# A change to a kernel

A Trainium2 kernel in raw Bass. Each change is traced through the code before it is run; then its result is given, and at the end why.

## The inputs

From the reference program:

~~~python
D_MODEL = 1024
BATCH = 1
SEQ = 512
DEPTH = 2
DEC_BATCH = 8
DEC_SEQ = 16
PAST_LEN = 512
CHUNK = 64
N_AB = (DEPTH + 1) // 2
N_ATT = DEPTH // 2
D_A = D_MODEL // 2
HEAD_A = 64
H_A = D_A // HEAD_A
DECAY_LORA = 64
AAA_LORA = 64
GATE_LORA = 128
A_COLS = 3 * D_A + DECAY_LORA + AAA_LORA + GATE_LORA
LNX_EPS = 64e-5
D_B = D_MODEL - D_A
GROUP_CH = 16
N_GROUPS = D_B // GROUP_CH
P_STATE = 64
AB_COLS = A_COLS + D_B
HEAD_DIM = 64
N_HEADS = D_MODEL // HEAD_DIM
N_KV = 4
GQ = N_HEADS // N_KV
WINDOW = 128
WIN_CHUNKS = WINDOW // CHUNK
WIN_BUF = min(WINDOW, PAST_LEN)
QKV_COLS = (N_HEADS + 2 * N_KV) * HEAD_DIM
SCALE = HEAD_DIM ** -0.5
D_FF = 4 * D_MODEL
RMS_EPS = 1e-6
kernel_name = 'hybrid_rwkv7_s5_swa_stream_step'
~~~

The reference program's inputs, by name, type and shape:

~~~text
x_prompt: float32 [1, 512, 1024]
x_sample: float32 [8, 16, 1024]
state_rwkv: float32 [1, 8, 8, 64, 64]
state_shift: float32 [1, 8, 1792]
state_ssm_re: float32 [1, 8, 32, 64]
state_ssm_im: float32 [1, 8, 32, 64]
cache_k: float32 [1, 8, 128, 4, 64]
cache_v: float32 [1, 8, 128, 4, 64]
norm_mix: float32 [2, 1024]
norm_ffn: float32 [2, 1024]
ab_w_in: float32 [1, 1024, 2304]
ab_mu: float32 [1, 1792]
rwkv_w0: float32 [1, 512]
rwkv_w2: float32 [1, 64, 512]
rwkv_a0: float32 [1, 512]
rwkv_a2: float32 [1, 64, 512]
rwkv_g2: float32 [1, 128, 512]
rwkv_k_k: float32 [1, 512]
rwkv_k_a: float32 [1, 512]
rwkv_r_k: float32 [1, 8, 64]
rwkv_lnx_w: float32 [1, 512]
rwkv_lnx_b: float32 [1, 512]
s5_lam_re: float32 [1, 32, 64]
s5_lam_im: float32 [1, 32, 64]
s5_log_dt: float32 [1, 32]
s5_b_re: float32 [1, 32, 64, 16]
s5_b_im: float32 [1, 32, 64, 16]
s5_c_re: float32 [1, 32, 16, 64]
s5_c_im: float32 [1, 32, 16, 64]
s5_d: float32 [1, 512]
s5_w_glu: float32 [1, 512, 512]
ab_w_out: float32 [1, 1024, 1024]
att_w_qkv: float32 [1, 1024, 1536]
att_q_norm: float32 [1, 64]
att_k_norm: float32 [1, 64]
att_sinks: float32 [1, 16]
att_w_out: float32 [1, 1024, 1024]
ffn_w1: float32 [2, 1024, 4096]
ffn_w2: float32 [2, 4096, 1024]
~~~

## The kernel

This version passes the check below. Parts that the changes do not touch are left out, as marked.

~~~python
from contextlib import ExitStack
import concourse.bass as bass
from concourse import mybir
F32 = mybir.dt.float32
F32R = mybir.dt.float32r
ALU = mybir.AluOpType
ACT = mybir.ActivationFunctionType
AX = mybir.AxisListType
P = 128
D = 1024
KT = D // P
NP_TOK, NB, ST = 512, 8, 16
T = NP_TOK + NB * ST
HALF = T // 2
# ... lines 15 to 39 left out
IN_TILES = [12, 13, 14, 15, 16, 17, 0, 1, 4, 5, 8, 9, 2, 3, 6, 7, 10, 11]
# ... lines 41 to 50 left out
C_L1, C_U1, C_LV = C_I64 + 64, C_I64 + 128, C_I64 + 192
C_ROW = C_LV + 5 * 64
# ... lines 53 to 56 left out
def hybrid_step(nc, xT, w, prm, cst, shift, w2a2, g2, wglu, bc5, h05, s0, ckT, cv, cko, cvo,
                y, o_shift, o_srw, o_prw, o_s5p, o_s5s, o_kv, o_ck, o_cv):
    with ExitStack() as ctx:
        def sb(name, shape, dt=F32, c=ctx):
            return c.enter_context(nc.sbuf_tensor(name, shape, dt))
        PS = ctx.enter_context(nc.psum_tensor("PS", [P, 8, 512], F32))
# ... lines 63 to 65 left out
        CS = sb("CS", [P, CST_COLS])
# ... lines 67 to 72 left out
        with ExitStack() as c0:
            GM = sb("GM", [P, 5 * 512], F32, c0)
            TT = sb("TT", [P, 5 * 256], F32, c0)
# ... lines 76 to 85 left out
        XHB, XLB = HH[:, 0:KT], HH[:, KT:2 * KT]
        with ExitStack() as c3:
            with ExitStack() as c10:
# ... lines 89 to 94 left out
                XM = sb("XM", [P, 5 * 128], F32, c10)
# ... lines 96 to 116 left out
            with ExitStack() as c5:
# ... lines 118 to 121 left out
                TP = sb("TP", [P, 5, T], F32, c5)
# ... lines 123 to 183 left out
        I64 = CS[:, C_I64:C_I64 + 64]
# ... lines 185 to 189 left out
        def half_mask(at):
            return CS[:, at:at + 64]
# ... lines 192 to 195 left out
        def sem(name):
            return ctx.enter_context(nc.semaphore(name))
# ... lines 198 to 234 left out
        lx_done, xm_ready, lt_done = sem("lx_done"), sem("xm_ready"), sem("lt_done")
        tt_first, tt_ready = sem("tt_first"), sem("tt_ready")
        au_done, au_ready, ro_done, o0_ready = (sem("au_done"), sem("au_ready"), sem("ro_done"),
                                                          sem("o0_ready"))
        um_ready, gh_done, gh_ready = sem("um_ready"), sem("gh_done"), sem("gh_ready")
        shifted, rate_ready, bo_ready = sem("shifted"), sem("rate_ready"), sem("bo_ready")
        gs_done, gs_ready, se_done, se_ready = sem("gs_done"), sem("gs_ready"), sem("se_done"), sem("se_ready")
        st_done, st_ready = sem("st_done"), sem("st_ready")
        oo_done, o_ready, ln_sum, ln_sq, ln_sd, ab_out = (sem("oo_done"), sem("o_ready"), sem("ln_sum"),
                                                          sem("ln_sq"), sem("ln_sd"), sem("ab_out"))
        qk_inv, qk_spread = sem("qk_inv"), sem("qk_spread")
        qk_sq, qk_sum, qk_rms, qk_ready = sem("qk_sq"), sem("qk_sum"), sem("qk_rms"), sem("qk_ready")
        v_pad, kd_ready, cache_in, vw_tr, vw_ready = (sem("v_pad"), sem("kd_ready"), sem("cache_in"), sem("vw_tr"),
                                                      sem("vw_ready"))
        qs_ready, ks_ready, ks_in = sem("qs_ready"), sem("ks_ready"), sem("ks_in")
        x_spilled = sem("x_spilled")
        sc_done, sm_sub, sm_exp, sm_p = sem("sc_done"), sem("sm_sub"), sem("sm_exp"), sem("sm_p")
        pt_tr, pt_ready, pv_done, o_hi, o_lo = sem("pt_tr"), sem("pt_ready"), sem("pv_done"), sem("o_hi"), sem("o_lo")
        stored = sem("stored")
        AO = N_IN + N_OUT + 4 * N_FF + N_QKV
        block = ctx.enter_context(nc.Block())
        def sequencer(eng, s):
            n = [0]
            def o(ins):
                n[0] += 1
                ins.then_inc(s, 1)
                eng.wait_ge(s, n[0])
            return o
        stages, at = {}, 0
        for name, n in (("in", N_IN), ("out", N_OUT), ("up00", N_FF), ("dn00", N_FF), ("up01", N_FF), ("dn01", N_FF),
                        ("qkv", N_QKV), ("ao", N_OUT), ("up10", N_FF), ("dn10", N_FF), ("up11", N_FF), ("dn11", N_FF)):
            stages[name] = (at, n)
            at += n
        assert at == SLOTS
        def unit0(name):
            return 2 * stages[name][0]
        def end_unit(name):
            return 2 * sum(stages[name])
        NORM_UNIT = {1: lambda k: unit0("out") + k + 1, 2: lambda k: unit0("dn01") + 2 * k + 2,
                     3: lambda k: unit0("ao") + k + 1}
        NORM_AT = {0: 0, 1: 2, 2: 3, 3: 4}
        GROUPS = [(0, 1), (2, 3), (4,)]
        BANK = [0, 2, 4]
        LEVELS = [5, 5, 3]
        LV_PAIR = sum(LEVELS)
        TOK_ORDER, TOK_BANK = [4, 0, 1, 2, 3], [4, 5, 4, 5, 4]
        NST = NCH - 1
        def place(t):
            return (t // 2, t % 2, 2) if t < 4 else (2, 0, 1)
        def gm_at(t, hh, a):
            g, i, n = place(t)
            return 1024 * g + 256 * (hh * n + i) + 64 * a
        def tt_at(t, a, hh):
            g, i, n = place(t)
            return 512 * g + 256 * i + 128 * a + 64 * hh
# ... lines 290 to 295 stand in the diff
        def group_banks(g, at):
            n = len(GROUPS[g])
            return PS[:, BANK[g]:BANK[g] + 2, at:at + 64 * n].rearrange("p c (i k) -> p i c k", k=64)
        def wa_bank(p, low):
            return 4 if p == 0 else 6
        LN_AT = 272
        def kk_at(p):
            return 0 if p == 0 else 256
        def kk_back_bank(p):
            return 4 if p == 0 else 6
        def bonus_bank(p):
            return 2 if p == 0 else 6
        def ln_bank(p):
            return 4 if p == NPAIR - 1 else 6
        def active(l):
            return [g for g in range(3) if LEVELS[g] > l]
        def lvn(p, l, g):
            return p * LV_PAIR + sum(len(active(m)) for m in range(l)) + active(l).index(g)
        @block.sync
        def _(sp):
            sp.dma_start(PR[:, :], prm).then_inc(params_in, 16)
            sp.dma_start(X[:, 0], xT[:, 0]).then_inc(x_in[0], 16)
            sp.dma_start(WR[:, 0], w[0]).then_inc(w_in[0], 16)
            for k in range(1, KT):
                sp.dma_start(X[:, k], xT[:, k]).then_inc(x_in[k], 16)
            sp.dma_start(CS[:, 0:2 * P], cst[:, 0:2 * P]).then_inc(ones_in, 16)
            sp.dma_start(WR[:, 1], w[1]).then_inc(w_in[1], 16)
            sp.dma_start(CS[:, 2 * P:C_RST], cst[:, 2 * P:C_RST]).then_inc(cst_in, 16)
            def load(i):
                for r in range(2):
                    sp.wait_ge(w_split, 4 * i + (2 * r - 2))
                    sp.dma_start(WR[:, r], w[bass.ds(2 * i + r, 1)].rearrange("a p c -> p (a c)")).then_inc(w_in[r], 16)
            def load_in(n):
                sp.wait_ge(w_split, 2 * n - 2)
                sp.dma_start(WR[:, n % 2], w[n]).then_inc(w_in[n % 2], 16)
            def toeplitz(j5):
                sp.wait_ge(gs5_evac, j5 + 1)
                sp.dma_start(GD[j5], GS5).then_inc(gd_out, 16)
                sp.wait_ge(gd_out, 16 * (j5 + 1))
                if j5 > 0:
                    sp.wait_ge(y5_done, j5)
                rows = GD[j5].rearrange("(g c) x -> c g x", c=16)
                for n in range(L5):
                    sp.dma_start(TOE[16 * (7 - n):16 * (8 - n), :, 16 * n:P], rows[:, :, 0:P - 16 * n]).then_inc(toe_in, 16)
            load_in(2)
            load_in(3)
            load_in(4)
            load_in(5)
            toeplitz(0)
            load_in(6)
            load_in(7)
# ... lines 347 to 375 left out
        @block.gpsimd
        def _(pool):
# ... lines 378 to 388 left out
            def mix(tile, dst):
# ... lines 390 to 393 left out
                o(gt(dst, dst, prm_col("mu", tile).broadcast_to((P, T)), M))
                gt(dst[:, 0:NP_TOK], dst[:, 0:NP_TOK], Z[:, tile, 1:1 + NP_TOK], A)
                return gt(ds_, ds_, zp[:, :, 1:1 + ST], A)
            def masked(a, src):
                four = (P, 4, 2, 64)
                return gt(TM3[:, a].rearrange("p b (h k) -> p b h k", h=2), src.unsqueeze(1).broadcast_to(four),
                          ROWM.unsqueeze(2).unsqueeze(3).broadcast_to(four), M).then_inc(um_ready, 1)
# ... lines 401 to 431 left out
        @block.tensor
        def _(pe):
# ... lines 434 to 446 left out
            def slot_as_ready(name, xh, xl, kt, wait, order, L=None):
# ... lines 448 to 456 left out
                for n, k in enumerate(order):
# ... lines 458 to 477 left out
            def slot(name, i, u, xh, xl, kt, first=None, between=None):
# ... lines 479 to 483 left out
                for j in range(2):
                    bank = first[j] if first else 2 * j
                    if name == "in" and i == 2:
                        pe.wait_ge(unit_evac, j + 1)
                    elif bank < 4:
                        pe.wait_ge(unit_evac, 2 * i + (2 * s0 + j - 1))
                    if bank == 4:
                        pe.wait_ge(rms_ready, 1)
                    for h in (range(2) if kt == KT else [j]):
                        out = PS[:, bank + (h if kt == KT else 0), 0:HALF]
# ... lines 494 to 570 left out
            def halves(bank, a, x):
                for h in range(2):
                    last = mm(PS[:, bank + h, 0:HALF], a, x[:, h * HALF:(h + 1) * HALF], start=True, stop=True)
# ... lines 574 to 593 left out
            for j5, at in enumerate(((10, 21), (13, 15), (15, 15), (17, 6))):
                for j in range(4):
                    S5_AT[at[0], at[1] + 9 * j] = (s5_y, j5, j)
            S5_AT[LORA_AT[0]], S5_AT[LORA_AT[1]] = (wa, 0, 0), (wa, 0, 1)
            def beside(i):
                def part(n):
                    at = (2 * i + (n - 1) // 48, (n - 1) % 48 + 1)
                    if at in S5_AT:
                        step, *what = S5_AT[at]
# ... lines 603 to 643 left out
                pe.wait_ge(bonus_in, p + 1)
                if p > 0:
                    pe.wait_ge(b_ready, p + 1)
                else:
                    pe.wait_ge(unit_evac, 2 * N_IN)
                if p > 0:
                    pe.wait_ge(*((glu_tanh, 2) if p == 1 else (ab_out, p - 1)))
                halves(bonus_bank(p), BD, BO[p % 3]).then_inc(bonus_sum, 1)
            QUADS = [(c, hh) for c in range(2) for hh in range(2)]
            def half(x):
                return slice(64 * x, 64 * x + 64)
            def chain(p, c):
                pe.wait_ge(st_ready, p * NCH + c)
                if c == 1:
                    pe.wait_ge(o0_ready, p + 1)
                for hh in range(2):
                    last = mm(PS[half(hh), 6, (c % 2) * CH:(c % 2 + 1) * CH], GH[half(hh), 0, c], SG[half(hh), c], start=True, stop=True)
                last.then_inc(st_done, 1)
            def outputs(p):
                pe.wait_ge(st_ready, (p + 1) * NCH)
                pe.wait_ge(se_ready, p + 1)
                if p + 1 < NPAIR:
                    pe.wait_ge(glu_tanh, 2 * p + 4)
                for c in range(NCH):
                    for hh in range(2):
                        mm(PS[half(hh), 6 + c // 5, (c % 5) * CH:(c % 5 + 1) * CH], SG[half(hh), c],
                           RT(p)[half(hh), c * CH:(c + 1) * CH], start=True, stop=True)
                for s in range(NB):
                    a = NP_TOK + s * ST
                    for hh in range(2):
                        last = mm(PS[half(hh), 7, a - HALF:a - HALF + ST], S0[half(hh), s], RT(p)[half(hh), a:a + ST],
                                  start=True, stop=True)
                last.then_inc(oo_done, 1)
            def by_token(p, i):
                t = TOK_ORDER[i]
                cols, b = slice(t * P, (t + 1) * P), TOK_BANK[i]
                if i >= 2:
                    pe.wait_ge(tok_ready, 5 * p + i - 1)
                tr(PS[:, b, 0:P], BETA[:, cols], IDN)
                tr(PS[:, b, P:2 * P], KAPPA(p)[:, cols], IDN)
                tr(PS[:, b, 2 * P:3 * P], RKV[:, 2, cols], IDN)
                tr(PS[:, b, 3 * P:4 * P], ARS[p % 2][:, t, 0], IDN).then_inc(tr_done, 1)
            def gram(p, g):
                n = len(GROUPS[g])
                for i, t in enumerate(GROUPS[g]):
                    for a, x in enumerate((BETA, KAPPA(p))):
                        for c, hh in QUADS:
                            at, tok = 256 * i + P * a, slice(t * P + 64 * c, t * P + 64 * c + 64)
                            last = mm(PS[half(c), BANK[g] + hh, at:at + P], x[half(hh), tok], ARS[p % 2][half(hh), t, :, half(c)],
                                      start=True, stop=True)
# ... lines 694 to 705 stand in the diff
                if p > 0:
                    pe.wait_ge(o_ready, p)
                else:
                    pe.wait_ge(g_out, 4)
                for t in range(5):
                    for hh in range(2):
                        at, gm = P * (t % 4) + 64 * hh, gm_at(t, hh, 2)
                        for c in range(2):
                            last = mm(PS[half(c), 6 + t // 4, at:at + 64], GM[half(c), gm:gm + 64], TOK[half(c), t, 2, half(hh)],
                                      start=True, stop=True)
                last.then_inc(u0_done, 1)
            def level_x(p, l):
                for g in active(l):
                    pe.wait_ge(*((tt_first, 3 * p + g + 1) if l == 0 else (tt_ready, lvn(p, l - 1, g) + 1)))
                    for i, t in enumerate(GROUPS[g]):
# ... lines 721 to 744 stand in the diff
                pe.wait_ge(u0_ready, p + 1)
                for i, t in enumerate(GROUPS[g]):
                    for hh in range(2):
                        at, t1 = 256 * i + P * hh, tt_at(t, 1, hh)
                        for c in range(2):
                            last = mm(PS[half(c), BANK[g], at:at + P], TT[half(c), t1:t1 + 64], TOK[half(c), t, 3:5, half(hh)],
                                      start=True, stop=True)
                last.then_inc(au_done, 1)
            def reads(p, g):
                for i, t in enumerate(GROUPS[g]):
                    for c, hh in QUADS:
                        br = gm_at(t, hh, 1)
                        mm(PS[half(hh), BANK[g] + c, 64 * i:64 * i + 64], AU[half(c), t, hh, 0], GM[half(c), br:br + 64],
                           start=True, stop=True)
            def tile_gh(p, g):
                pe.wait_ge(au_ready, 3 * p + g + 2)
                reads(p, g)
                for i, t in enumerate(GROUPS[g]):
                    at, ah = 256 + 64 * i, 384 + 64 * i
                    for c, hh in QUADS:
                        mm(PS[half(hh), BANK[g] + c, at:at + 64], AU[half(c), t, hh, 0], TOK[half(c), t, 0, half(hh)],
                           start=True, stop=True)
                    for c, hh in QUADS:
                        mm(PS[half(hh), BANK[g] + c, ah:ah + 64], TOK[half(c), t, 0, half(hh)], AU[half(c), t, hh, 1],
                           start=True, stop=False)
                    for c, hh in QUADS:
                        last = mm(PS[half(hh), BANK[g] + c, ah:ah + 64], TOK[half(c), t, 1, half(hh)], TOK[half(c), t, 2, half(hh)],
                                  start=False, stop=True)
                last.then_inc(gh_done, 1)
            def outputs_in(p):
                pe.wait_ge(*((bonus_ready, p + 2) if p + 1 < NPAIR else (ab_out, p)))
                for t in range(5):
                    for c, hh in QUADS:
                        br = gm_at(t, hh, 1)
                        mm(PS[half(hh), 6 + c, 64 * t:64 * t + 64], AU[half(c), t, hh, 1], GM[half(c), br:br + 64],
                           start=True, stop=False)
                    for c, hh in QUADS:
                        kr = gm_at(t, hh, 3)
                        last = mm(PS[half(hh), 6 + c, 64 * t:64 * t + 64], TOK[half(c), t, 2, half(hh)],
                                  GM[half(c), kr:kr + 64], start=False, stop=True)
                last.then_inc(ro_done, 1)
            def sample_g(p):
                pe.wait_ge(au_ready, 3 * p + 1)
                if p + 1 < NPAIR:
                    pe.wait_ge(kk_norm, p + 2)
                if p > 0:
                    pe.wait_ge(ln_sd, p)
                reads(p, 2)
                pe.wait_ge(um_ready, 3 * p + 1)
                for c, hh in QUADS:
# ... lines 795 to 931 left out
            def query_sums(p):
                pe.wait_ge(qk_sq, 2 * p + 4)
                for m in range(2):
                    for t in range(5):
                        at = 10 * m + 2 * t
                        last = mm(PS[:, 2, at:at + 2], SC[:, m, t * P:(t + 1) * P], BD[:, 0:P:64], start=True, stop=True)
# ... lines 938 to 1099 left out
        @block.scalar
        def _(act):
            o = sequencer(act, act_seq)
            fn = nc.scalar.activation
            def halves(bank):
                return PS[:, bank:bank + 2, 0:HALF]
            def h2(ap):
                return ap.rearrange("p (h t) -> p h t", h=2)
            def norm(L, n):
                xh = XHB if L == 0 else XH
                for k in range(KT):
# ... lines 1111 to 1117 left out
                    fn(xh[:, k], X[:, k], ACT.Copy, scale=prm_col("g", 8 * L + k)).then_inc(xn_hi, 1)
# ... lines 1119 to 1146 left out
            def transposed_powers(j5):
                for ri in range(2):
# ... lines 1149 to 1151 left out
                    fn(M1[:, ri].rearrange("p j c -> p (j c)"), PS[:, 4 + ri, :], ACT.Copy).then_inc(m1_ready, 1)
            def inputs_apart(j5):
# ... lines 1154 to 1156 left out
                for g in range(2):
                    q = slice(64 * g, 64 * g + 64)
                    last = fn(BBP[q, :, :, 16 * g:16 * g + 16], BB[q, :, 4 * j5:4 * j5 + 4], ACT.Copy)
                last.then_inc(bbp_ready, 1)
            def ends(j5):
# ... lines 1162 to 1165 left out
                fn(RHO[:, :, 1:NCP], S5[:, 10, 4 * j5:4 * j5 + 4].unsqueeze(2).broadcast_to((P, 4, NCP - 1)), ACT.Copy)
                for ri in range(2):
                    act.wait_ge(xs_done, 2 * j5 + ri + 1)
                    fn(XS[:, ri].rearrange("p j c -> p (j c)"), PS[:, 4 + ri, 0:4 * NC5], ACT.Copy).then_inc(xs_evac, 1)
# ... lines 1170 to 1184 left out
            def low_ranks():
# ... lines 1186 to 1188 left out
                fn(TL[:, 1], TL[:, 1], ACT.Copy, bias=0.5, scale=0.5).then_inc(lora_act, 1)
# ... lines 1190 to 1204 left out
                gelu_tanh(0)
                inputs_apart(2)
                u_in(3)
                transposed_powers(2)
                ends(2)
                gelu_square(1)
                gelu_tanh(1)
                transposed_powers(3)
                ends(3)
                inputs_apart(3)
                gelu_square(2)
                gelu_tanh(2)
                act.dma_start(W2[:, :], w2a2).then_inc(lora_w_in, 16)
                act.dma_start(RST, cst[:, C_RST:CST_COLS]).then_inc(rst_in, 16)
                act.wait_ge(hs_ready, 4)
                act.dma_start(o_s5p, HE[:, :, :]).then_inc(stored, 16)
                act.dma_start(o_s5s, HB[:, :, 2]).then_inc(stored, 16)
                low_ranks()
                squares(0)
                low_rank(0, 0)
                low_rank(0, 1)
                decays(0)
                kk_root(0)
                gelu_square(3)
                gelu_tanh(3)
                act.wait_ge(zl_ready, 1)
                act.dma_start(o_shift, ZL[:, :, :]).then_inc(stored, 16)
            def glu(j, h):
                act.wait_ge(glu_done, 2 * j + h + 1)
                fn(GO[j][:, h * HALF:(h + 1) * HALF], PS[:, 7, 0:HALF], ACT.Tanh, scale=0.25).then_inc(glu_tanh, 1)
            def squares(p):
                act.wait_ge(mixed, 2 * p + 2)
                if p == 0:
                    act.wait_ge(stored, 16 * 4)
                else:
                    act.wait_ge(feat_ready, p)
                fn(TP[:, 4], RKV[:, 1], ACT.Square, scale=prm_col("k_k", p)).then_inc(kk_sq, 1)
            def low_rank(p, low):
                act.wait_ge(wa_done, 2 * p + low + 1)
                fn(h2(TP[:, 2 + low]), halves(wa_bank(p, low)), ACT.Tanh, bias=HP[:, 4 * low + p:4 * low + p + 1],
                   scale=0.5).then_inc(wa_act, 1)
            def kk_root(p):
                act.wait_ge(kk_sum, p + 1)
                fn(KN[:, 0:10], PS[:, 5, kk_at(p):kk_at(p) + 10], ACT.Sqrt).then_inc(kk_norm, 1)
            def decays(p):
                act.wait_ge(cs_ready, p + 1)
                fn(TP[:, 0], TP[:, 0], ACT.Exp)
                o(fn(TP[:, 2], TP[:, 1], ACT.Exp))
                fn(TP[:, 1], TP[:, 1], ACT.Exp, scale=-1.0).then_inc(decay_exp, 1)
            def level_t(p, l):
                for g in active(l):
                    n = len(GROUPS[g])
                    act.wait_ge(lt_done, lvn(p, l, g) + 1)
                    tf, ps = TT[:, 512 * g:512 * g + 256 * n], PS[:, BANK[g] + 1, 0:256 * n]
                    if l + 1 == LEVELS[g]:
                        tf = tf.rearrange("p (i a k) -> p i a k", a=2, k=P)[:, :, 1]
                        ps = ps.rearrange("p (i a k) -> p i a k", a=2, k=P)[:, :, 1]
                    fn(tf, ps, ACT.Copy).then_inc(tt_ready, 1)
            def tile_u0(p):
                act.wait_ge(u0_done, p + 1)
                fn(TOK[:, 0:4, 4], PS[:, 6, :].rearrange("p (i k) -> p i k", i=4), ACT.Copy)
                fn(TOK[:, 4, 4], PS[:, 7, 0:P], ACT.Copy).then_inc(u0_ready, 1)
            def tile_au(p, at, g):
                t0, n = GROUPS[g][0], len(GROUPS[g])
                act.wait_ge(au_done, 3 * p + at + 1)
                fn(AU[:, t0:t0 + n].rearrange("p i h a k -> p (i h a k)"), PS[:, BANK[g], 0:256 * n],
                   ACT.Copy).then_inc(au_ready, 1)
            def tile_o0(p):
                act.wait_ge(ro_done, p + 1)
                fn(O0.rearrange("p (i c k) -> p i c k", c=2, k=64), PS[:, 6:8, 0:HALF].rearrange("p c (i k) -> p i c k", k=64),
                   ACT.Copy).then_inc(o0_ready, 1)
            def finish_center(p):
                act.wait_ge(ln_sum, 3 * p + 1)
                fn(h2(LC(p)), halves(ln_bank(p)), ACT.Copy)
                fn(h2(LO(p)), halves(ln_bank(p)), ACT.Square).then_inc(ln_sq, 1)
            def rate_in(p):
                act.wait_ge(wa_act, 2 * p + 1)
                fn(TP[:, 0], TP[:, 2], ACT.Copy, bias=-0.5 * EXPM05, scale=-0.5 * EXPM05).then_inc(rate_ready, 1)
            def bonus_bias(p):
                act.wait_ge(bonus_ready, p + 1)
                fn(BO[p % 3], BO[p % 3], ACT.Identity, bias=prm_col("lnb", p)).then_inc(bo_ready, 1)
            def mix_shift(tile, dst):
                ds_ = dst[:, NP_TOK:T].rearrange("p (b t) -> p b t", b=NB)
                zp = Z[:, tile, 1 + NP_TOK:ZW].rearrange("p (b t) -> p b t", b=NB)
                fn(dst[:, 0:NP_TOK], Z[:, tile, 0:NP_TOK], ACT.Copy, scale=prm_col("mu", tile))
                fn(ds_, zp[:, :, 0:ST], ACT.Copy, scale=prm_col("mu", tile)).then_inc(shifted, 1)
            def next_keys(p):
                act.wait_ge(bk_ready, 2 * p)
                mix_shift(4 + p, RKV[:, 1])
            def next_reads(p):
                act.wait_ge(feat_ready, p)
                mix_shift(p, RKV[:, 0])
            def next_values(p):
                act.wait_ge(tr_done, 5 * p)
                act.wait_ge(bonus_ready, p)
                mix_shift(8 + p, RKV[:, 2])
            def finish_sd(p):
                act.wait_ge(ln_sum, 3 * p + 2)
                fn(KN[:, 10:20], PS[:, 5, LN_AT:LN_AT + 10], ACT.Sqrt, bias=prm_col("eps_ln"), scale=1.0 / 64).then_inc(ln_sd, 1)
            def state_out(p):
                act.wait_ge(st_ready, (p + 1) * NCH)
                act.dma_start(o_prw[p], SG[:, NCH]).then_inc(prw_stored, 16)
            def tiles(p):
                nxt, prev = p + 1 < NPAIR, p > 0
                if p == 0:
                    act.wait_ge(y5_done, 4)
                    act.dma_start(G2[:, :], g2).then_inc(g2_in, 16)
                for i, t in enumerate(TOK_ORDER):
                    act.wait_ge(tr_done, 5 * p + i + 1)
                    fn(TOK[:, t, 0:4].rearrange("p a c -> p (a c)"), PS[:, TOK_BANK[i], :], ACT.Copy).then_inc(tok_ready, 1)
                    if nxt and i == 1:
# ... lines 1316 to 1371 left out
            def ab_high(k):
                if k < 4:
                    act.wait_ge(ab_out, k + 1)
                    fn(XHB[:, k], Z[:, k, 0:T], ACT.Copy).then_inc(xn_hi, 1)
                else:
                    act.wait_ge(glu_out, k - 3)
                    fn(prompt_cols(XHB[:, k]), GO5[k - 4][:, :, 0:NCP], ACT.Copy, scale=0.25)
                    for h in range(2):
                        last = fn(sample_cols(XHB[:, k], h), GO5[k - 4][:, :, NCP + h * NB:NCP + (h + 1) * NB], ACT.Copy,
# ... lines 1381 to 1407 left out
            def value_rows(lo, hi):
                for n in range(lo, hi):
                    act.wait_ge(vw_tr, n + 1)
                    if n < NCH:
                        fn(VW[:, n], PS[:, 4 + n % 4, 0:256], ACT.Copy).then_inc(vw_ready, 1)
                    else:
                        fn(VS[CH:KEYS, n - NCH], PS[0:ST, 4 + n % 4, 0:256], ACT.Copy).then_inc(vw_ready, 1)
# ... lines 1415 to 1427 left out
            def transposed(i):
# ... lines 1429 to 1434 left out
                fn(PT[0:kk, g:g + 4].rearrange("p g q -> p (g q)"), PS[0:kk, 6, :], ACT.Copy).then_inc(pt_ready, 1)
            def out_high(i):
                act.wait_ge(pv_done, i + 1)
                ps, dst = o_tiles(i, XHB)
                fn(dst, ps, ACT.Copy).then_inc(o_hi, 1)
# ... lines 1440 to 1503 left out
        @block.vector
        def _(dve):
# ... lines 1506 to 1511 left out
            def halves(bank):
                return PS[:, bank:bank + 2, 0:HALF]
# ... lines 1514 to 1523 left out
            def evac_in(u):
                dve.wait_ge(unit_done, u + 1)
                tile, bank = IN_TILES[u], {2: 6, 3: 4}.get(u, 2 * (u % 2))
                ps, c0 = [PS[:, bank, 0:HALF], PS[:, bank + 1, 0:HALF]], NP_TOK - HALF
                if tile < A_TILES:
                    tt(Z[:, tile, 1:1 + HALF], ps[0], RSTD[:, 0:HALF], M)
                    tt(Z[:, tile, 1 + HALF:1 + NP_TOK], ps[1][:, 0:c0], RSTD[:, HALF:NP_TOK], M)
                    zs = Z[:, tile, 1 + NP_TOK:ZW].rearrange("p (b t) -> p b t", b=NB)
                    last = tt(zs[:, :, 1:1 + ST], ps[1][:, c0:HALF].rearrange("p (b t) -> p b t", b=NB),
                              RSTD[:, NP_TOK:T].rearrange("p (b t) -> p b t", b=NB), M)
                else:
                    uf, c5 = UF[:, tile - A_TILES], HALF // L5
                    tt(uf[:, :, 0:c5], ps[0].rearrange("p (c t) -> p t c", t=L5),
                       RSTD[:, 0:HALF].rearrange("p (c t) -> p t c", t=L5), M)
                    tt(uf[:, :, c5:NCP], ps[1][:, 0:c0].rearrange("p (c t) -> p t c", t=L5),
                       RSTD[:, HALF:NP_TOK].rearrange("p (c t) -> p t c", t=L5), M)
                    us, rs = [x.rearrange("p (b h t) -> p h t b", h=2, t=L5) for x in (ps[1][:, c0:HALF], RSTD[:, NP_TOK:T])]
# ... lines 1541 to 1572 left out
            def s5_scalars():
# ... lines 1574 to 1591 left out
                for k in (1, 2, 4):
                    a = [PW[:, ri, :, 1:k + 1] for ri in range(2)]
                    b = [PW[:, ri, :, k:k + 1].broadcast_to((P, NPR5, k)) for ri in range(2)]
                    cmul([(PW[:, 0, :, k + 1:2 * k + 1], PW[:, 1, :, k + 1:2 * k + 1], ident)], a, b, tmps((NPR5, k)))
                    yield
            def s5_inputs():
# ... lines 1598 to 1614 left out
                coef = [s[13].unsqueeze(2).broadcast_to((P, NPR5, 16)), s[14].unsqueeze(2).broadcast_to((P, NPR5, 16))]
# ... lines 1616 to 1618 left out
            def s5_turns():
# ... lines 1620 to 1627 left out
                for k in (1, 2, 4, 8, 16, 32):
                    n = min(k, NCP - 1 - k)
                    b = [ET[:, ri, :, k:k + 1].broadcast_to((P, NPR5, n)) for ri in range(2)]
# ... lines 1631 to 1633 left out
            def s5_powers(j5):
# ... lines 1635 to 1638 left out
                a = [PW[:, ri, pr, 0:L5].unsqueeze(3).broadcast_to(shape) for ri in range(2)]
                b = [BB[:, ri, pr].unsqueeze(2).broadcast_to(shape) for ri in range(2)]
# ... lines 1641 to 1649 left out
            def s5_outs(j5):
                pr = slice(4 * j5, 4 * j5 + 4)
                shape = (P, 4, L5 + 1, 16)
                a = [PW[:, ri, pr].unsqueeze(3).broadcast_to(shape) for ri in range(2)]
                b = [BC[:, 2 + ri, pr].unsqueeze(2).broadcast_to(shape) for ri in range(2)]
# ... lines 1655 to 1671 left out
            def s5_samples(j5):
                pr = slice(4 * j5, 4 * j5 + 4)
                two = (P, 2, 4, NB)
                p8 = [PW[:, ri, pr, L5:L5 + 1].unsqueeze(1).broadcast_to(two) for ri in range(2)]
# ... lines 1676 to 1686 left out
            def s5_states(j5):
# ... lines 1688 to 1690 left out
                e = [ET[:, ri, pr].unsqueeze(1).broadcast_to(both) for ri in range(2)]
# ... lines 1692 to 1770 left out
            def kk_inverse(p):
# ... lines 1772 to 1774 left out
                v.tensor_copy(TP[:, 4].rearrange("p (a c) -> p a c", c=64),
                              KN[:, 0:10].unsqueeze(2).broadcast_to((P, 10, 64))).then_inc(kk_inv, 1)
            def kk_scale(p):
                T4, T5, bank = TP[:, 3], TP[:, 4], kk_back_bank(p)
                dve.wait_ge(kk_spread, p + 1)
                o(tt(T5, PS[:, bank:bank + 2, :].rearrange("p a c -> p (a c)")[:, 0:T], KAPPA(p), M))
# ... lines 1781 to 1803 left out
            def finish_3(p):
                dve.wait_ge(ln_sd, p + 1)
                o(v.reciprocal(KN[:, 10:20], KN[:, 10:20]))
                v.tensor_copy(LS.rearrange("p (a c) -> p a c", c=64),
                              KN[:, 10:20].unsqueeze(2).broadcast_to((P, 10, 64))).then_inc(ln_inv, 1)
# ... lines 1809 to 1861 left out
                s5_states(1)
                evac_in(11)
                s5_powers(3)
                evac_in(12)
                s5_outs(2)
                s5_kernel(2)
                gelu_arg(1)
                evac_in(13)
                s5_states(2)
                evac_in(14)
                gelu_out(1)
                s5_outs(3)
                s5_kernel(3)
                s5_states(3)
                evac_in(15)
                gelu_arg(2)
                gelu_out(2)
                mix_first()
                dve.wait_ge(unit_evac, 2 * N_IN - 2)
                last_columns(0, 10)
                decay_sums(0)
                evac_in(16)
                rates(0)
                bonus_terms(0)
                evac_in(17)
                dve.wait_ge(unit_evac, 2 * N_IN)
                last_columns(10, A_TILES)
                kk_inverse(0)
                kk_scale(0)
                beta_kappa(0)
                reads_in(0)
                bonus(0)
                gelu_arg(3)
                gelu_out(3)
            def tile_gm(p, g):
                n = len(GROUPS[g])
                dve.wait_ge(gram_done, 3 * p + g + 1)
                mask = cstt(C_PS if g < 2 else C_SS)
                dst = GM[:, 1024 * g:1024 * g + 512 * n]
                if n == 2:
                    shape = (P, 8, P)
                    src = PS[:, BANK[g]:BANK[g] + 2, :].rearrange("p h (a c) -> p (h a) c", c=P)
                    dst, mask = dst.rearrange("p (a c) -> p a c", c=P), mask.unsqueeze(1).broadcast_to(shape)
                else:
                    shape = (P, 2, 2, P)
                    src = PS[:, BANK[g]:BANK[g] + 2, 0:256].rearrange("p h (a c) -> p h a c", c=P)
                    dst = dst.rearrange("p (h a c) -> p h a c", h=2, c=P)
                    mask = mask.unsqueeze(1).unsqueeze(1).broadcast_to(shape)
                o(tt(dst, src, mask, M))
                ba = GM[:, 1024 * g:1024 * g + 512 * n].rearrange("p (h i a k) -> p h i a k", h=2, a=4, k=64)[:, :, :, 0]
                tt(ba, ba, I64.unsqueeze(1).unsqueeze(1).broadcast_to((P, 2, n, 64)), A).then_inc(gm_ready, 1)
# ... lines 1913 to 1924 stand in the diff
                    dve.wait_ge(lx_done, lvn(p, l, g) + 1)
                    tt(XM[:, 256 * g:256 * g + P * n].rearrange("p (a k) -> p a k", k=64),
                       PS[:, BANK[g], 0:P * n].rearrange("p (a k) -> p a k", k=64),
                       half_mask(C_LV + 64 * l).unsqueeze(1).broadcast_to((P, 2 * n, 64)), M).then_inc(xm_ready, 1)
            def tile_rt(p, g):
                t0, n = GROUPS[g][0], len(GROUPS[g])
                return tt(group_tokens(RT(p), g), group_banks(g, 0),
                          ARS[p % 2][:, t0:t0 + n, 1].rearrange("p i (c k) -> p i c k", c=2), A)
            def tile_gh(p, g):
                ch, n = 4 * g, len(GROUPS[g])
                four = (P, n, 2, 64)
                dve.wait_ge(gh_done, 2 * p + g + 1)
                gh, gg = [GH[:, a, ch:ch + 4].rearrange("p (i c) k -> p i c k", c=2) for a in (1, 0)]
                pend = PEND[:, p % 2, ch:ch + 4].rearrange("p (i c) -> p i c", c=2).unsqueeze(3).broadcast_to(four)
                last = tt(gh, group_banks(g, 384), pend, M)
                if g == 0:
                    o(last)
                    v.tensor_copy(SG[:, 1], GH[:, 1, 0]).then_inc(st_ready, 1)
                tt(gg, group_banks(g, 256), I64.unsqueeze(1).unsqueeze(1).broadcast_to(four), A)
                tile_rt(p, g).then_inc(gh_ready, 1)
            def sample_rt(p):
                dve.wait_ge(gs_done, 2 * p + 1)
                tile_rt(p, 2)
                tt(GS[:, 0].rearrange("p (c b) k -> p c b k", c=2), PS[:, 4:6, 256:512].rearrange("p c (b k) -> p c b k", b=4),
                   I64.unsqueeze(1).unsqueeze(1).broadcast_to((P, 2, 4, 64)), A).then_inc(gs_ready, 1)
            def sample_hs(p):
                dve.wait_ge(gs_done, 2 * p + 2)
                four = (P, 2, 4, 64)
                pend = PEND[:, p % 2, NCH:NCH + NB].rearrange("p (c b) -> p c b", c=2).unsqueeze(3).broadcast_to(four)
                tt(GS[:, 1].rearrange("p (c b) k -> p c b k", c=2),
                   PS[:, 4:6, 0:256].rearrange("p c (b k) -> p c b k", b=4), pend, M).then_inc(gs_ready, 1)
            def sample_state(p):
                dve.wait_ge(se_done, p + 1)
                if p > 0:
                    dve.wait_ge(srw_stored, 16 * p)
                pend = PEND[:, p % 2, NCH:NCH + NB].unsqueeze(2).broadcast_to((P, NB, 64))
                o(tt(SRO[:, :, :], PS[:, 5, :].rearrange("p (b k) -> p b k", b=NB), pend, M))
                tt(SRO[:, :, :], SRO[:, :, :], GS[:, 1], A).then_inc(se_ready, 1)
            def chain(p, c):
                dve.wait_ge(st_done, p * NST + c)
                stt(SG[:, c + 1], PS[:, 6, (c % 2) * CH:(c % 2 + 1) * CH], PEND[:, p % 2, c:c + 1], GH[:, 1, c], M, A).then_inc(st_ready, 1)
            def front(p):
                def steps(*cs):
                    for c in cs:
                        if p > 0:
                            chain(p - 1, c)
                steps(1, 2)
                tile_gm(p, 0)
                steps(3, 4)
                tile_gm(p, 1)
                steps(5, 6, 7)
                tile_gm(p, 2)
                tile_first(p, 0)
                if p > 0:
                    finish_1(p - 1)
                tile_first(p, 1)
                tile_first(p, 2)
# ... lines 1982 to 2100 left out
            def spread_in(p):
# ... lines 2102 to 2104 left out
                tt(SPL.rearrange("p (a h c) -> p a h c", a=2, h=2),
                   RQ[:, p].rearrange("p (a t h) -> p a t h", a=2, h=2)[:, :, 4].unsqueeze(3).broadcast_to((P, 2, 2, 64)),
                   prm_cols("qrow").unsqueeze(1).unsqueeze(1).broadcast_to((P, 2, 2, 64)), M).then_inc(qk_inv, 1)
# ... lines 2108 to 2134 left out
            def unit_views(i):
                kv, kk = i // KV_UNITS, P if i % KV_UNITS < 4 else KEYS
                sink = (SK[:, 4 * kv:4 * kv + 4].rearrange("p (a b) -> p a b", a=2) if kk == P
                        else SK[:, 16 + 2 * kv:18 + 2 * kv].unsqueeze(2).broadcast_to((P, 2, 2)))
                ps = PS[:, 4:6, 0:2 * kk].rearrange("p h (a k) -> p h a k", a=2)
                sm = [SM[:, i % 2, a, 0:4].rearrange("p (h a) -> p h a", h=2) for a in range(6)]
                e = ee(i)[:, 0:4 * kk].rearrange("p (h a k) -> p h a k", h=2, a=2)
                return ps, sink, sm, e, (P, 2, 2, kk)
            def less_max(i):
                kv, t = i // KV_UNITS, i % KV_UNITS
                ps, sink, sm, e, shape = unit_views(i)
# ... lines 2146 to 2151 left out
                o(v.tensor_reduce(sm[0], ps, AX.X, ALU.max))
# ... lines 2153 to 2157 left out
            def over_sum(i):
                ps, sink, sm, e, shape = unit_views(i)
# ... lines 2160 to 2162 left out
                tt(e, e, sm[5].unsqueeze(3).broadcast_to(shape), M).then_inc(sm_p, 1)
            def out_low(i):
                dve.wait_ge(o_hi, i + 1)
                ps, dst = o_tiles(i, XLB)
                _, hi = o_tiles(i, XHB)
                tt(dst, ps, hi.bitcast(F32), S_).then_inc(o_lo, 1)
# ... lines 2169 to 2239 left out
def constants():
    import numpy as np
    r, c = np.arange(P)[:, None], np.arange(P)[None, :]
    tiles = [r == c, r >= 0 * c, r // 64 == c // 64]
    r, c = r % 64, c[:, 0:64]
    for ch in (CH, ST):
        same = r // ch == c // ch
# ... lines 2247 to 2256 left out
    tiles.append(np.broadcast_to(np.where(t < NP_TOK, t % CH, t % ST) != 0, (P, T)))
    return np.concatenate(tiles, axis=1).astype(np.float32)
def cols(a):
    return a.reshape(-1, P).T
def kernel(**inputs):
# ... lines 2262 to 2294 left out
    parts += [const(1e-6), const(64e-6), const(64e-5), const(np.pi / 2), cols(x["s5_d"][0]), pairs(x["s5_lam_re"][0]), pairs(x["s5_lam_im"][0]),
              pairs(np.broadcast_to(x["s5_log_dt"][0][:, None], (32, 64)))]
    parts += [np.broadcast_to(sinks.transpose(0, 2, 1).reshape(1, 16), (P, 16)),
              np.broadcast_to(sinks.transpose(1, 0, 2)[None, :, None], (4, 2, ST, 4, 2)).reshape(P, 8),
              np.broadcast_to(x["att_q_norm"][0].reshape(1, 64), (P, 64))]
# ... lines 2300 to 2317 left out
    args += [nc.dram_tensor(f"out_{i}", s, F32, kind="ExternalOutput").ap() for i, s in enumerate(SHAPES)]
# ... lines 2319 to 2336 left out
~~~

## The check

Each version is built for the chip and then run in the instruction-level simulator with its race detector on. The run must end, and the outputs must be finite and agree with the reference within bounds. A version can fail by a data race, a semaphore race, a deadlock, NaN or inf, wrong values, a read of memory that it has not written, or a refusal by the build. The simulator fills memory that was never written with NaN and refuses most reads of bytes that still belong to an earlier tile.

## Change 1, to the kernel above

~~~diff
--- before.py
+++ after.py
@@ -290,6 +290,10 @@
         def xm_at(t, hh):
             g, i, n = place(t)
             return 256 * g + 128 * i + 64 * hh
+        def turned(t, hh, l, c):
+            g, i, n = place(t)
+            swap = {0: 0, 1: 1, 2: l % 2, 3: (l + 1) % 2}[2 * i + hh] if l < LEVELS[g] else 0
+            return c ^ swap
         def group_tokens(ap2d, g):
             t0, n = GROUPS[g][0], len(GROUPS[g])
             return ap2d[:, t0 * P:(t0 + n) * P].rearrange("p (i c k) -> p i c k", c=2, k=64)
@@ -694,12 +698,16 @@
                 last.then_inc(gram_done, 1)
             def first_level(p, g):
                 pe.wait_ge(gm_ready, 3 * p + g + 1)
-                for i, t in enumerate(GROUPS[g]):
-                    for hh in range(2):
-                        gm = gm_at(t, hh, 0)
-                        for c in range(2):
-                            last = mm(PS[half(c), BANK[g] + hh, 64 * i:64 * i + 64], GM[half(c), gm:gm + 64], I64[half(c)],
-                                      start=True, stop=True)
+                for a in range(2):
+                    for i, t in enumerate(GROUPS[g]):
+                        for hh in range(2):
+                            at, gm = 256 * i + P * a + 64 * hh, gm_at(t, hh, 0)
+                            for c in range(2):
+                                block, one = GM[half(c), gm:gm + 64], I64[half(c)]
+                                if a == 0:
+                                    mm(PS[half(c), BANK[g], at:at + 64], block, one, start=True, stop=True)
+                                else:
+                                    last = mm(PS[half(turned(t, hh, 0, c)), BANK[g], at:at + 64], one, block, start=True, stop=True)
                 last.then_inc(lv_done, 1)
             def values_in(p):
                 pe.wait_ge(tok_ready, 5 * p + 5)
@@ -721,24 +729,20 @@
                         for hh in range(2):
                             at, gm, t0 = P * i + 64 * hh, gm_at(t, hh, 0), tt_at(t, 0, hh)
                             for c in range(2):
-                                last = mm(PS[half(c), BANK[g], at:at + 64], GM[half(c), gm:gm + 64], TT[half(c), t0:t0 + 64],
-                                          start=True, stop=True)
+                                last = mm(PS[half(turned(t, hh, l, c)), BANK[g], at:at + 64], GM[half(c), gm:gm + 64],
+                                          TT[half(c), t0:t0 + 64], start=True, stop=True)
                     last.then_inc(lx_done, 1)
             def level_t(p, l):
                 for g in active(l):
                     pe.wait_ge(xm_ready, lvn(p, l, g) + 1)
-                    for i, t in enumerate(GROUPS[g]):
-                        for hh in range(2):
-                            xm, t1 = xm_at(t, hh), tt_at(t, 1, hh)
-                            if l + 1 < LEVELS[g]:
-                                at = 256 * i + 64 * hh
-                                for c in range(2):
-                                    mm(PS[half(c), BANK[g] + 1, at:at + 64], TT[half(c), t1:t1 + 64], XM[half(c), xm:xm + 64],
-                                       start=True, stop=True)
-                            at = 256 * i + P + 64 * hh
-                            for c in range(2):
-                                last = mm(PS[half(c), BANK[g] + 1, at:at + 64], XM[half(c), xm:xm + 64], TT[half(c), t1:t1 + 64],
-                                          start=True, stop=True)
+                    lanes = [(i, t, hh, c) for i, t in enumerate(GROUPS[g]) for hh in range(2) for c in range(2)]
+                    for i, t, hh, c in lanes if l + 1 < LEVELS[g] else []:
+                        at, xm, t1, v = 256 * i + 64 * hh, xm_at(t, hh), tt_at(t, 1, hh), half(turned(t, hh, l, c))
+                        mm(PS[half(c), BANK[g] + 1, at:at + 64], TT[v, t1:t1 + 64], XM[v, xm:xm + 64], start=True, stop=True)
+                    for i, t, hh, c in sorted(lanes, key=lambda x: (x[2], x[0])):
+                        at, xm, t1, v = 256 * i + P + 64 * hh, xm_at(t, hh), tt_at(t, 1, hh), half(turned(t, hh, l, c))
+                        last = mm(PS[half(turned(t, hh, l + 1, c)), BANK[g] + 1, at:at + 64], XM[v, xm:xm + 64], TT[v, t1:t1 + 64],
+                                  start=True, stop=True)
                     last.then_inc(lt_done, 1)
             def tile_au(p, g):
                 pe.wait_ge(tt_ready, lvn(p, LEVELS[g] - 1, g) + 1)
@@ -1913,12 +1917,11 @@
             def tile_first(p, g):
                 n = len(GROUPS[g])
                 dve.wait_ge(lv_done, 3 * p + g + 1)
-                tv = TT[:, 512 * g:512 * g + 256 * n].rearrange("p (i a h k) -> p h i a k", a=2, h=2, k=64)
-                ba = GM[:, 1024 * g:1024 * g + 512 * n].rearrange("p (h i a k) -> p h i a k", h=2, a=4, k=64)
-                ps = PS[:, BANK[g]:BANK[g] + 2, 0:64 * n].rearrange("p h (i k) -> p h i k", k=64)
-                four = (P, 2, n, 64)
-                tt(tv[:, :, :, 1], ba[:, :, :, 0], half_mask(C_U1).unsqueeze(1).unsqueeze(1).broadcast_to(four), M)
-                tt(tv[:, :, :, 0], ps, half_mask(C_L1).unsqueeze(1).unsqueeze(1).broadcast_to(four), M).then_inc(tt_first, 1)
+                tv = TT[:, 512 * g:512 * g + 256 * n].rearrange("p (i a h k) -> p a i h k", a=2, h=2, k=64)
+                ps = PS[:, BANK[g], 0:256 * n].rearrange("p (i a h k) -> p a i h k", a=2, h=2, k=64)
+                for a, at in enumerate((C_L1, C_U1)):
+                    last = tt(tv[:, a], ps[:, a], half_mask(at).unsqueeze(1).unsqueeze(1).broadcast_to((P, n, 2, 64)), M)
+                last.then_inc(tt_first, 1)
             def level_x(p, l):
                 for g in active(l):
                     n = len(GROUPS[g])
~~~

### Trace

1. Hunks in order.
 - New helper `turned(t, hh, l, c)` returns the half `c ^ swap`, with the swap picked by lane `2 * i + hh` and level.
 - PE `first_level`: formerly transposed blocks into banks `BANK[g] + hh`; now a=0 (transposes) and a=1 (plain copies through `I64`) both go into bank `BANK[g]`, columns `256 * i + P * a + 64 * hh`. `lv_done` is kept.
 - PE `level_x`: the output half becomes `turned(t, hh, l, c)`.
 - PE `level_t`: operands are read at half `v`, the second product lands in `turned(..., l + 1, c)`, the loops are split and the second is sorted by `(hh, i)`. `lt_done` is kept.
 - DVE `tile_first`: both halves of TT now come from PSUM bank `BANK[g]`; the read of GM is gone. `tt_first` is kept.

2. `turned` by hand. g=0 holds t=0 and t=1, lanes 0 to 3. At l=0 the swaps are 0,1,0,1; at l=1 they are 0,1,1,0; at l=4 they are 0,1,0,1; at l=5 `l < LEVELS[g]` fails and all are 0. For g=2 only lanes 0 and 1 exist (swaps 0,1), with 0 from l=3. The dictionary covers every lane.

3. Does `first_level` give the old TT values? Matmul is `lhsT.T @ rhs`. For a=0, `block, one` gives the transpose, as before. For a=1, `one, block` gives the block itself, which the old vector code read as `ba[:, :, :, 0]`. `tt_at` is 512g+256i+128a+64hh, and the new PSUM offset is 256i+128a+64hh, which the `p (i a h k)` view matches. For n=2 the last block ends at 256+128+64+64=512, exactly one bank. The values agree.

4. Are the masks valid on a swapped half? `constants` uses `r, c = r % 64, c[:, 0:64]` and `same = r // ch == c // ch`, so the visible row indexing repeats per half. The lines that append each mask are left out, but their row index is already modulo 64. The masked block is the same on either half, and this closes.

5. Do the halves meet through the levels? Lane 1, l=0, c=0: TT a=1 lies in half 1. `level_x` reads GM half 0 and TT a=0 half 0, and writes half 1; XM is masked in place, half 1. `level_t` takes v=half 1 for both operands, writes a=0 into half 0, and a=1 into `turned(..., 1, 0)`, half 1. Lane 2 at l=0 reads half 0 and writes a=1 to half 1, which l=1 expects. At l=4, a=1 goes to `turned(..., 5, c)`=c, as `tile_au` reads `TT[half(c), t1:t1 + 64]`. For g=2 the return is at l=2. The arithmetic closes, and every row of each copied block is written because c=0 and c=1 fill opposite halves.

6. Cross-engine order. `first_level` overwrites `BANK[g]` after `gm_ready`, which the second vector instruction of `tile_gm` raises after `o(...)` waited for the PSUM read. `tile_first` waits `lv_done`, now incremented by the last a=1 matmul; matmuls complete in program order by the Trainium skill's TensorE page. `level_x` at l=0 waits `tt_first` at 3p+g+1, incremented by the second vector op. Does it cover the first op's write? The Vector queue is strict FIFO by that skill, and the earlier version likewise had two writes under one increment; a separate `lv_done` reader does not exist. The scalar copies still wait `lt_done`, and XM still waits `lx_done`. No wait was removed.

7. Operand rules. `tile_first` has one PSUM input and one SBUF mask, fp32 out. In the matmuls both operands start in the same half: `GM[half(c)]` with `I64[half(c)]`, `GM[half(c)]` with `TT[half(c)]`, `TT[v]` with `XM[v]`. Output starts are 0 or 64. Crossed halves are already used legally in `gram`. `start=True` clears bits only, and every new group is a single matmul, so no partial sum is lost.

8. Which row tiles write which bank? The row tile follows the operands' start, the column tile the output's start. The old level code had row half c into column half c: two row tiles in one bank but in different quadrants. Where the visible code crosses, it divides banks by row tile: `gram` reads `x[half(hh), tok]` into `BANK[g] + hh`; `reads` takes `AU[half(c), ...]` into `BANK[g] + c`; `outputs_in` uses `6 + c`.

9. New `first_level`, g=0, a=1, i=0. hh=0: row half 0 to output half 0, row half 1 to half 1, bank 0, columns 128 to 191. hh=1: row half 0 to output half 1, row half 1 to half 0, bank 0, columns 192 to 255. So row tiles 0 and 64 both write partitions 0-63 of bank 0, in neighbouring instructions, with no wait between. The preceding hh=0 write from row half 1 into output half 1 is directly followed by one from row half 0 into that same half.

10. Can queue order save it? The Trainium skill's PSUM page says different row tiles may not access one PSUM bank at once and that software must synchronise them; its measurement found the error at 4 or more fp32 columns in one bank and quadrant. These writes are 64 columns wide. The TensorE page says matmuls on distinct row groups run concurrently, starting about 4 ns apart, so program-order completion does not keep the accesses apart. Disjoint columns do not help.

11. The same in the other places. `level_x`, l=0, g=0: lane 0 straight, lane 1 crossed, all in bank 0. `level_t` first set: lane 1 takes row half 1 into output half 0 of bank 1, after lane 0 took row half 0 there. Second set, sorted: lane 0 straight, lane 2 crossed (v=0, output turned at l=1), again bank 1. For g=2 it recurs in `first_level`, `level_x` and every level of `level_t`. It occurs on every pair.

12. Weighing: values, coverage and semaphore counts close. The remaining fault is the unordered writes of two row tiles into the same bank and quadrants, met first in `first_level` of group 0. Whether the detector watches two matmuls of one queue for this is not printed, so some chance of a pass remains. The forecast is a PSUM bank conflict.

Verdict before the run: it fails with a data race (chance of passing: 42 in 100).

### Result

The version failed with a data race.

~~~text
PsumBankConflict: PSUM bank conflict (core 0): PE WRITE(PS) and the earlier PE WRITE(PS) both use PSUM bank 0, partitions 64-95, and nothing orders them: the earlier instruction is PE instruction #1176 and engine PE is only synchronized with PE instructions through #1158. PSUM collision: two Tensor Engine matmuls from different row tiles (stationary operands at SBUF partitions 64 and 0, tiling mode 64x64) write the same PSUM bank quadrant (partitions 64-127 and 64-127) without ordering. The PE array runs different row tiles of one tiling mode concurrently; on trn2 this is NRT error 1004 (PSUM_COLLISION) at 4 or more fp32 columns per matmul and silently wrong sums at 1-2 columns.
Prior Instruction I-1633 :  PE Matmult out=[dt.float32@PS_set+262272:[[4096, 64], [1, 64]]] in=[dt.float32@GM_set+163840:[[2560, 64], [1, 64]], dt.float32@CS_set+124800:[[1940, 64], [1, 64]]] start_tensor_calc=True stop_tensor_calc=True tile_size=(64, 64) tile_position=(64, 64) 
Current Instruction I-1634 :  PE Matmult out=[dt.float32@PS_set+262336:[[4096, 64], [1, 64]]] in=[dt.float32@GM_set+512:[[2560, 64], [1, 64]], dt.float32@CS_set+640:[[1940, 64], [1, 64]]] start_tensor_calc=True stop_tensor_calc=True tile_size=(64, 64) tile_position=(0, 64) 
~~~

## Trying a fix

Step 9 found this fault: instruction I-1633 at tile_position (64, 64) is the straight `hh=0`, `c=1` copy, and I-1634 at (0, 64) is the crossed `hh=1`, `c=0` copy. Both write bank 0, partitions 64 to 127. Step 11's `level_x` and `level_t` need the same ordering.

~~~diff
--- before.py
+++ after.py
@@ -697,6 +697,15 @@
                                       start=True, stop=True)
                 last.then_inc(gram_done, 1)
+            def straight_then_crossed(bank, products, done, k):
+                for crossed in range(2):
+                    for src, dst, at, x, y in products:
+                        if (src + dst) % 2 == crossed:
+                            last = mm(PS[half(dst), bank, at:at + 64], x, y, start=True, stop=True)
+                    last.then_inc(done, 1)
+                    if crossed == 0:
+                        pe.wait_ge(done, 2 * k + 1)
             def first_level(p, g):
                 pe.wait_ge(gm_ready, 3 * p + g + 1)
+                products = []
                 for a in range(2):
                     for i, t in enumerate(GROUPS[g]):
@@ -706,8 +715,8 @@
                                 block, one = GM[half(c), gm:gm + 64], I64[half(c)]
                                 if a == 0:
-                                    mm(PS[half(c), BANK[g], at:at + 64], block, one, start=True, stop=True)
+                                    products.append((c, c, at, block, one))
                                 else:
-                                    last = mm(PS[half(turned(t, hh, 0, c)), BANK[g], at:at + 64], one, block, start=True, stop=True)
-                last.then_inc(lv_done, 1)
+                                    products.append((c, turned(t, hh, 0, c), at, one, block))
+                straight_then_crossed(BANK[g], products, lv_done, 3 * p + g)
             def values_in(p):
                 pe.wait_ge(tok_ready, 5 * p + 5)
@@ -726,23 +735,23 @@
                 for g in active(l):
                     pe.wait_ge(*((tt_first, 3 * p + g + 1) if l == 0 else (tt_ready, lvn(p, l - 1, g) + 1)))
+                    products = []
                     for i, t in enumerate(GROUPS[g]):
                         for hh in range(2):
                             at, gm, t0 = P * i + 64 * hh, gm_at(t, hh, 0), tt_at(t, 0, hh)
                             for c in range(2):
-                                last = mm(PS[half(turned(t, hh, l, c)), BANK[g], at:at + 64], GM[half(c), gm:gm + 64],
-                                          TT[half(c), t0:t0 + 64], start=True, stop=True)
-                    last.then_inc(lx_done, 1)
+                                products.append((c, turned(t, hh, l, c), at, GM[half(c), gm:gm + 64], TT[half(c), t0:t0 + 64]))
+                    straight_then_crossed(BANK[g], products, lx_done, lvn(p, l, g))
             def level_t(p, l):
                 for g in active(l):
                     pe.wait_ge(xm_ready, lvn(p, l, g) + 1)
                     lanes = [(i, t, hh, c) for i, t in enumerate(GROUPS[g]) for hh in range(2) for c in range(2)]
+                    products = []
                     for i, t, hh, c in lanes if l + 1 < LEVELS[g] else []:
-                        at, xm, t1, v = 256 * i + 64 * hh, xm_at(t, hh), tt_at(t, 1, hh), half(turned(t, hh, l, c))
-                        mm(PS[half(c), BANK[g] + 1, at:at + 64], TT[v, t1:t1 + 64], XM[v, xm:xm + 64], start=True, stop=True)
+                        at, xm, t1, r = 256 * i + 64 * hh, xm_at(t, hh), tt_at(t, 1, hh), turned(t, hh, l, c)
+                        products.append((r, c, at, TT[half(r), t1:t1 + 64], XM[half(r), xm:xm + 64]))
                     for i, t, hh, c in sorted(lanes, key=lambda x: (x[2], x[0])):
-                        at, xm, t1, v = 256 * i + P + 64 * hh, xm_at(t, hh), tt_at(t, 1, hh), half(turned(t, hh, l, c))
-                        last = mm(PS[half(turned(t, hh, l + 1, c)), BANK[g] + 1, at:at + 64], XM[v, xm:xm + 64], TT[v, t1:t1 + 64],
-                                  start=True, stop=True)
-                    last.then_inc(lt_done, 1)
+                        at, xm, t1, r = 256 * i + P + 64 * hh, xm_at(t, hh), tt_at(t, 1, hh), turned(t, hh, l, c)
+                        products.append((r, turned(t, hh, l + 1, c), at, XM[half(r), xm:xm + 64], TT[half(r), t1:t1 + 64]))
+                    straight_then_crossed(BANK[g] + 1, products, lt_done, lvn(p, l, g))
             def tile_au(p, g):
                 pe.wait_ge(tt_ready, lvn(p, LEVELS[g] - 1, g) + 1)
@@ -1259,5 +1268,5 @@
                 for g in active(l):
                     n = len(GROUPS[g])
-                    act.wait_ge(lt_done, lvn(p, l, g) + 1)
+                    act.wait_ge(lt_done, 2 * (lvn(p, l, g) + 1))
                     tf, ps = TT[:, 512 * g:512 * g + 256 * n], PS[:, BANK[g] + 1, 0:256 * n]
                     if l + 1 == LEVELS[g]:
@@ -1917,5 +1926,5 @@
             def tile_first(p, g):
                 n = len(GROUPS[g])
-                dve.wait_ge(lv_done, 3 * p + g + 1)
+                dve.wait_ge(lv_done, 2 * (3 * p + g + 1))
                 tv = TT[:, 512 * g:512 * g + 256 * n].rearrange("p (i a h k) -> p a i h k", a=2, h=2, k=64)
                 ps = PS[:, BANK[g], 0:256 * n].rearrange("p (i a h k) -> p a i h k", a=2, h=2, k=64)
@@ -1926,5 +1935,5 @@
                 for g in active(l):
                     n = len(GROUPS[g])
-                    dve.wait_ge(lx_done, lvn(p, l, g) + 1)
+                    dve.wait_ge(lx_done, 2 * (lvn(p, l, g) + 1))
                     tt(XM[:, 256 * g:256 * g + P * n].rearrange("p (a k) -> p a k", k=64),
                        PS[:, BANK[g], 0:P * n].rearrange("p (a k) -> p a k", k=64),
~~~

Each phase issues its straight products, waits for their increment, and then issues its crossed ones. Within either set an output half receives one row tile, and both sets are nonempty in every phase. Every phase now adds two to `lv_done`, `lx_done` or `lt_done`, and the three printed consumers wait for the even count. No semaphore is added. The main risk is a left-out wait on one of these three that still expects the old count; a fault hidden behind the first is less likely. Chance of passing: 83 in 100.

The patched version passed the check.

The run confirms the ordering and the doubled counts in the simulator; the patched version was not run on a chip. The patch cures the fault: in `first_level`, `level_x` and `level_t`, straight products complete before crossed ones start. It gives up the overlap of those two sets, which share a bank. That no left-out line waits on the old counts was a guess, and the run showed no fault from it. No run tested one hunk alone.

## Why change 1 failed

The deciding rule stands in the message and in the Trainium skill's PSUM page: software must order different row tiles of one tiling mode that write one bank and quadrant, with error 1004 at 4 or more columns. These write 64, so a chip would raise that error. Before the change, `first_level`, `level_x` and `level_t` wrote row half c into `PS[half(c), ...]`, one row tile per quadrant.

The trace in hindsight. The forecast was right, and by the real cause. Step 9 decided it, naming row half 1 then row half 0 into output half 1, the printed pair.

Step 9 has one false detail: partitions 0-63 written by both row tiles "in neighbouring instructions". For i=0 the writes to half 0 are hh=0, c=0 and hh=1, c=1, three instructions apart; the adjacent pair is in half 1.

Step 4 rested partly on the left-out mask lines. The patched version keeps the turned halves and the mask lines as they were, and its outputs agreed with the reference, which supports that step. Step 12's doubt, whether the detector watches two matmuls of one queue, is settled: it does. The recurrences in step 11 follow from the code, but the failing run stopped before showing them, and the patch mended all three places at once.

To carry over. When a change makes a matmul read one partition half and write the other, list row tile, tiling mode, bank and output quadrant for each matmul, and check that wherever one bank quadrant gets two row tiles of one tiling mode, a wait or an explicit drain that covers the earlier tile's matmuls stands between them.
